# A change to a kernel

A Trainium2 kernel in raw Bass. Each change is traced through the code before it is run; then its result is given, and at the end why.

## The inputs

From the reference program:

~~~python
D_MODEL = 1024
BATCH = 1
SEQ = 512
DEPTH = 1
DEC_BATCH = 8
DEC_SEQ = 16
PAST_LEN = 512
CHUNK = 64
D_CONV = 1024
CONV_W = 3
N_RET_HEADS = 4
RET_DK = 256
RET_DV = 512
D_RET_QK = N_RET_HEADS * RET_DK
D_RET_V = N_RET_HEADS * RET_DV
D_FF = 2816
ROPE_BASE = 10000.0
LN_EPS = 1e-5
GN_EPS = 1e-6
ALPHA = (2 * DEPTH) ** 0.25
BETA = (8 * DEPTH) ** -0.25
SPLITS = (D_CONV, D_CONV, D_CONV, D_RET_QK, D_RET_QK, D_RET_V, D_RET_V, D_MODEL, D_MODEL)
D_IN = sum(SPLITS)
kernel_name = "hybrid_shortconv_retention_macaron_deepnorm_step"
_drawn_inputs = setup_inputs
def setup_inputs(seed: int = 0) -> dict:
    key = jax.random.key(seed)
    ks = jax.random.split(key, 24)
    f32 = jnp.float32
    def nrm(k, shape, scale):
        return jax.random.normal(k, shape, f32) * scale
    def gain(k):
        return 1.0 + nrm(k, (DEPTH, D_MODEL), 0.02)
    def bias(k):
        return nrm(k, (DEPTH, D_MODEL), 0.02)
    col_scale = jnp.concatenate([
        jnp.full((n,), BETA if i in (2, 5) else 1.0, f32) for i, n in enumerate(SPLITS)])
    return {
        "x_prompt": nrm(ks[0], (BATCH, SEQ, D_MODEL), 1.0),
        "x_sample": nrm(ks[1], (DEC_BATCH, DEC_SEQ, D_MODEL), 1.0),
        "cache_conv": nrm(ks[2], (DEPTH, DEC_BATCH, CONV_W - 1, D_CONV), 1.0),
        "state_ret": nrm(ks[3], (DEPTH, DEC_BATCH, N_RET_HEADS, RET_DK, RET_DV), 1.0),
        "ln1_g": gain(ks[4]),
        "ln1_b": bias(ks[5]),
        "ffn1_w_up": nrm(ks[6], (DEPTH, D_MODEL, 2 * D_FF), D_MODEL ** -0.5),
        "ffn1_w_down": nrm(ks[7], (DEPTH, D_FF, D_MODEL), BETA * D_FF ** -0.5),
        "w_in": nrm(ks[8], (DEPTH, D_MODEL, D_IN), D_MODEL ** -0.5) * col_scale,
        "conv_w": nrm(ks[9], (DEPTH, CONV_W, D_CONV), CONV_W ** -0.5),
        "w_conv_br": nrm(ks[10], (DEPTH, D_CONV, D_MODEL), BETA * D_CONV ** -0.5),
        "w_ret_br": nrm(ks[11], (DEPTH, D_RET_V, D_MODEL), BETA * D_RET_V ** -0.5),
        "w_out": nrm(ks[12], (DEPTH, D_MODEL, D_MODEL), BETA * D_MODEL ** -0.5),
        "ln2_g": gain(ks[13]),
        "ln2_b": bias(ks[14]),
        "ffn2_w_up": nrm(ks[15], (DEPTH, D_MODEL, 2 * D_FF), D_MODEL ** -0.5),
        "ffn2_w_down": nrm(ks[16], (DEPTH, D_FF, D_MODEL), BETA * D_FF ** -0.5),
        "ln3_g": gain(ks[17]),
        "ln3_b": bias(ks[18]),
    }
def setup_inputs(seed=0):
    import zlib
    import numpy as np
    out = dict(_drawn_inputs(seed))
    spreads = {}
    factors = {'ln2_g': 2.717, 'ln2_b': 2.836, 'ln3_g': 2.875, 'ln3_b': 2.903}
    for name, (base, spread) in spreads.items():
        noise = np.random.default_rng([zlib.crc32(name.encode()), seed]).standard_normal(out[name].shape)
        drawn = base * np.exp(spread * noise) if base else spread * noise
        out[name] = __import__('jax').numpy.asarray(drawn.astype(out[name].dtype))
    for name, factor in factors.items():
        out[name] = (out[name] * factor).astype(out[name].dtype)
    return out
~~~

## The kernel

This version passes the check below. Parts that the changes do not touch are left out, as marked.

~~~python
from contextlib import ExitStack
import concourse.bass as bass
import numpy as np
from concourse import mybir
D = 1024
NP, NS_, TS = 512, 8, 16
NT = NP + NS_ * TS
TT = NT // 128
PT = NP // 128
HALF = NT // 2
KT = D // 128
D_FF = 2816
# ... lines 13 to 17 left out
ALPHA = 2.0 ** 0.25
LN_EPS, GN_EPS = 1e-5, 1e-6
ROPE_BASE = 10000.0
# ... lines 21 to 32 stand in the diff
HEAD_CHUNKS = 9
SWISH_TILES = 3
GATE_UNITS = 6
CHUNKS = 2 * FFN_CHUNKS + GATE_UNITS + KT + H * HEAD_CHUNKS + KT
HEAD_BANKS = 62
# ... lines 38 to 44 stand in the diff
    return ([c for c in range(SECOND - DOWN_PARTS)] + [SECOND - DOWN_PARTS + n for n in DOWN_LATE] +
            [c for c in range(SECOND, LAST - OUT_PARTS)] + [LAST - OUT_PARTS + n for n in OUT_LATE] +
            [c for c in range(LAST, CHUNKS)])
# ... lines 48 to 50 left out
def slots():
    holds, out = [None] * NSPL, []
    for c in range(CHUNKS):
        if c in EXTRA_SLOT:
            out.append(EXTRA_SLOT[c])
            continue
        r = min(range(NSPL), key=lambda n: -1 if holds[n] is None else released(holds[n]))
        holds[r] = c
        out.append(r)
    return out
SLOTS = slots()
def slot_of(c):
    return SLOTS[c]
def used_before(c):
    earlier = [e for e in range(c) if SLOTS[e] == SLOTS[c]]
    return released(earlier[-1]) if earlier else 0
HEADS = SECOND + GATE_UNITS + KT
VALUES_BY_ACT = [HEADS + HEAD_CHUNKS * i + 3 for i in range(H)]
# ... lines 69 to 75 stand in the diff
                                                 ("s5", "gc3")))
               for what in ("cc", "ch", "q", "k") + more + ("cb",)]
QUAD_COUNT = (QUADS, len(PROJECTIONS), QUADS)
# ... lines 79 to 83 left out
def stage_of(n):
    return sum(n >= at for at in QUAD_START[1:])
# ... lines 86 to 96 left out
    return sum(is_swish(p) for p in range(q))
# ... lines 98 to 102 left out
    return sum(is_spilled(p) for p in range(parity, q, 2))
# ... lines 104 to 108 left out
    def __init__(self, at=0):
        self.at = at
# ... lines 111 to 114 left out
    def add(self, k=1):
        self.at += k
# ... lines 117 to 165 left out
HIGHS_BEFORE = {q: 1 + max(n for n, piece in enumerate(HIGH_ORDER) if piece[1] <= q) for q in range(2)}
# ... lines 167 to 173 left out
def final_bank(t, half):
    return t + 4 * half if t < PT else 8 + 4 * half
def bank_roles(b):
    return (0, 6, 7) if b == 6 else (b, (b + 1) % 8, (b + 2) % 8)
def build_layer(nc, a):
    f32, f32r = mybir.dt.float32, mybir.dt.float32r
    ALU, ACT = mybir.AluOpType, mybir.ActivationFunctionType
    ctx = ExitStack()
    with ctx:
        def sb(name, shape, dt=f32):
# ... lines 184 to 189 stand in the diff
        xl_at = (nc.sbuf_base + 31) // 32 * 32
        xl = sb("xl", [128, KT, NT], f32r)
        assert xl_at == xh_at + 4 * KT * NT
        raw_at = (nc.sbuf_base + 31) // 32 * 32
        raw = sb("raw", [128, NSPL, D])
        wl = nc.alloc_sbuf_tensor_at("wl", [128, NSPL, D], f32r, offset=raw_at)
        wh = sb("wh", [128, NSPL, D], f32r)
# ... lines 197 to 199 left out
        rt = sb("rt", [128, 4, TT + 1])
        convw = sb("convw", [128, 3, KT])
        ones = sb("ones", [128, HALF], f32r)
# ... lines 203 to 209 left out
        class Region:
            def __init__(self, at=slab):
                self.at = at
            def take(self, name, shape, dt=f32):
                at = self.at
                self.at += -(-4 * int(np.prod(shape[1:])) // 32) * 32
                assert self.at <= end, (name, self.at, end)
                return nc.alloc_sbuf_tensor_at(name, shape, dt, offset=at)
            def level_with(self, other_at):
                self.at += (other_at - self.at) % LEVEL
# ... lines 220 to 236 left out
        x_first = Region(h_at).take("x_first", [128, 2, KT, HALF])
# ... lines 238 to 271 left out
        on = Region(hm.at).take("on", [128, 5, DV])
# ... lines 273 to 276 left out
        rope = Region(hm.at).take("rope", [128, 2, NT])
        sk = Region(og_at)
        k4 = [sk.take(n, [128, DK], f32r) for n in ("k4h", "k4l")]
        sv = Region(hm.at + 2 * 4 * NT)
        v4 = [sv.take(n, [128, DV], f32r) for n in ("v4h", "v4l")]
        sg = hm.take("sg", [128, 4, NT])
        z_kept = Region(sums_at).take("z_kept", [128, TT, D])
        y = Region(sums_at).take("y", [128, TT, D])
        squares = t32[:, :, 0:D]
        cm = Region(sums_at)
        zh, zl = cm.take("zh", [128, KT, NT], f32r), cm.take("zl", [128, KT, NT], f32r)
        xt = Region(sums_at + 4 * 16 * HALF)
        xt.level_with(xh_at)
        t_at = [xt.at + 16 * HALF * n for n in range(4)]
        raw_x, wl_x, wh_x = [], [], []
        for n, (raw_at, hi_at) in enumerate(((t_at[1], t_at[2]), (t_at[0], t_at[3]))):
# ... lines 293 to 310 stand in the diff
        chain_full, chain_copied = sem("chain_full"), sem("chain_copied")
        y_full = sem("y_full")
        c22_made, quad_summed = sem("c22_made"), sem("quad_summed")
        sig_made, h_summed, h_hi = sem("sig_made"), sem("h_summed"), sem("h_hi")
        t_summed, t_hi, t_ready = sem("t_summed"), sem("t_hi"), sem("t_ready")
        chunk_used = sem("chunk_used")
        psum_full, psum_free = sem("psum_full"), sem("psum_free")
        x_in = [sem(f"x_in{n}") for n in range(len(X_PIECES))]
        consts_in, z_in, ln_in, table_in, rope_in, cache_in = (
            sem(n) for n in ("consts_in", "z_in", "ln_in", "table_in", "rope_in", "cache_in"))
        gate_made, gates_saved = sem("gate_made"), sem("gates_saved")
        spilled = [sem(f"spilled{i}") for i in range(2)]
        last_gates_saved, mix_saved = sem("last_gates_saved"), sem("mix_saved")
        gate_c_in = [sem(f"gate_c_in{i}") for i in range(KT // 2)]
        conv_made, conv_hi = sem("conv_made"), sem("conv_hi")
# ... lines 326 to 329 left out
        act_done = sem("act_done")
        x_ready = sem("x_ready")
# ... lines 332 to 348 left out
        ones_made = sem("ones_made")
        block = ctx.enter_context(nc.Block())
        def cols(k, w, of):
            return of[:, k * w:(k + 1) * w]
# ... lines 353 to 376 left out
        def gated_parts(n):
            dp, pt = (n // 2, n % 2) if n < 4 else (n - 4, None)
            dvs = slice(2 * dp, 2 * dp + 2)
            if n < 4:
                def part(t):
                    return t[:, dvs, 256 * pt:256 * pt + 256].rearrange("p k (t r) -> p t k r", t=2)
                tmp = ogt[:, 512 * pt:512 * pt + 512].rearrange("p (t k r) -> p t k r", t=2, k=2)
                return part(ogh), part(ogl), tmp, part(sg)
            at = 1024 if n == 4 else 0
            return (ogh[:, dvs, NP:NT], ogl[:, dvs, NP:NT],
                    ogt[:, at:at + 256].rearrange("p (k r) -> p k r", k=2), sg[:, dvs, NP:NT])
# ... lines 388 to 391 left out
        def slot_free(engine, c):
            if c == CHUNKS - 1:
                engine.wait_ge(chain_full, chained(QUAD_START[2] + QUADS - 1, P7))
            elif c == FIRST_IN_DEAD[0]:
                engine.wait_ge(chain_full, chained(QUADS - 1, P7))
            elif c in FIRST_IN_DEAD:
# ... lines 398 to 403 stand in the diff
            def load(n):
                for _ in range(n):
                    c = ck.at
                    r = slot_of(c)
                    slot_free(sync, c)
                    sync.dma_start(w_raw(r), a["weights"][c]).then_inc(raw_loaded[r], 16)
                    ck.add()
            def load_quad(stage):
# ... lines 412 to 414 left out
                for part, what in ((0, S3), (1, A22)):
                    slot = 2 * (n % NQRAW) + part
                    if n >= NQRAW:
                        sync.wait_ge(quad_ready, operand(n - NQRAW, what))
                    sync.dma_start(qraw[:, slot, :], a["quads"][2 * n + part]).then_inc(quad_loaded[slot], 16)
                qk.add()
            def load_x(n):
                half, ks = X_PIECES[n]
                f = slice(ks[0], ks[-1] + 1)
# ... lines 424 to 442 stand in the diff
                    load(1)
                    for _ in range(3):
                        load_quad(2 * k)
                    load(1)
            def spill(q):
# ... lines 448 to 450 left out
                if is_gate(q):
                    sync.wait_ge(gate_made, gates_made(q))
                    at = 2 * int(what[2])
                    dst = a["gate_c" if what[1] == "c" else "gate_r"][:, at:at + 2, :]
                elif is_swish(q):
                    sync.wait_ge(swish_made, swishes(q + 1))
                    (h0, m0), (h1, m1) = swish_tiles(int(what[1]))
                    dst = (a["swish"][h0, :, m0:m1 + 1, :] if h0 == h1 else
                           a["swish"][h0:h1 + 1, :, m0, :].rearrange("h p c -> p h c"))
                else:
                    sync.wait_ge(psum_free, PROJ_BANKS + 3 * (q + 1))
                    dst = a["qk"][j, "qk".index(what)]
                sync.dma_start(dst, tiles_of(ctp[q % 2])).then_inc(spilled[q % 2], 16)
            def projections():
                load(4)
                fourth = SECOND + FIRST_UNITS - 1
                sync.wait_ge(raw_loaded[slot_of(fourth)], 16 * loads_of_slot(fourth))
                sync.wait_ge(hi_loaded[slot_of(fourth)], 16 * high_loads_of_slot(fourth))
# ... lines 469 to 490 left out
            def head_loads(i):
                load(HEAD_CHUNKS - 2)
                sync.wait_ge(psum_full, HEADS_BANKS + i * HEAD_BANKS + U_O0 + 1)
# ... lines 494 to 506 left out
            sync.wait_ge(psum_full, HEADS_BANKS + (H - 1) * HEAD_BANKS + U_T)
# ... lines 508 to 524 left out
            sync.dma_start(cols(1, 512, y_rows(TT - 1)), cols(1, 512, y[:, TT - 1, :])).then_inc(y_out, 16)
            assert (ck.at, qk.at) == (CHUNKS, sum(QUAD_COUNT))
        @block.gpsimd
        def _(pool):
            ck, hk, qk = Count(FIRST_HI), Count(FIRST_HI), Count()
            def high(n):
                while hk.at < min(n, CHUNKS):
                    c = hk.at
                    r = slot_of(c)
                    if c not in BY_ACT:
                        slot_free(pool, c)
                        pool.dma_start(w_hi(r), a["weights"][c]).then_inc(hi_loaded[r], 16)
                    hk.add()
            def low():
# ... lines 539 to 541 left out
                pool.wait_ge(raw_loaded[r], 16 * loads_of_slot(c))
# ... lines 543 to 572 left out
            def ffn(k):
# ... lines 574 to 632 left out
        def _(pe):
            ck, bk, hr, zr, hd, kc = (Count() for _ in range(6))
            owed = [False]
            def mm(out, lhs, rhs, start, stop, adds=False):
                ins = nc.tensor.matmul(out, lhs, rhs, start=start, stop=stop, skip_group_check=adds)
                if owed[0]:
                    owed[0] = False
                    ins.then_inc(chunk_used, 1)
                return ins
            def mm3(out, lhs, rhs, start, stop, adds=False):
                mm(out, lhs[1], rhs[0], start, False, adds)
                mm(out, lhs[0], rhs[1], False, False, adds)
                return mm(out, lhs[0], rhs[0], False, stop, adds)
# ... lines 646 to 650 left out
                return b
            def chunk():
                s = slot_of(ck.at)
# ... lines 654 to 661 stand in the diff
                    mm(ps[:, b, 0:HALF], ones[:, 0:128], ones[:, :], True, True)
            def unit(w_of, x_hi, x_lo, kts, x_wait=None):
                b = bank(2)
                for half in range(2):
                    c = slice(half * HALF, (half + 1) * HALF)
                    for k in range(kts):
                        if x_wait:
                            x_wait(half, k)
                        last = mm3(ps[:, (b + half) % 8, 0:HALF], w_of(k), (x_hi[:, k, c], x_lo[:, k, c]),
                                   k == 0, k == kts - 1)
                    last.then_inc(psum_full, 1)
            def by_halves(own, w_ofs, x, kts, before_half, chunk_each=False, before_unit=None,
                          before_k=None):
                for half in range(2):
                    before_half(half)
                    c = slice(half * HALF, (half + 1) * HALF)
                    for u, w_of in enumerate(w_ofs):
                        if before_unit:
                            before_unit(half, u)
                        for k in range(kts):
                            if before_k:
                                before_k(half, u, k)
                            last = mm3(ps[:, (own + 2 * u) % 8 + half, 0:HALF], w_of(k),
                                       (x[0][:, k, c], x[1][:, k, c]), k == 0, k == kts - 1)
                        if half == 1:
                            last.then_inc(psum_full, 2)
                            owed[0] = chunk_each
            def unit_of_chunk(x_hi=xh, x_lo=xl, x_wait=None):
                s = chunk()
                unit(lambda k: (cols(k, 128, w_hi(s)), cols(k, 128, w_lo(s))), x_hi, x_lo, KT, x_wait)
                owed[0] = True
            def natural(n_chunks, l_hi, l_lo, before=None, led=None):
                b0 = bk.at - LEAD if led is not None else bk.at
                def product(s, k, t):
# ... lines 696 to 698 left out
                    last = mm3(ps[:, (b0 + t) % 8, :], (l_hi[:, k, tok], l_lo[:, k, tok]),
                               (cols(kk, 512, w_hi(s)), cols(kk, 512, w_lo(s))),
                               k == 0, k == 2 * n_chunks - 1)
                    if k == 2 * n_chunks - 1:
                        last.then_inc(psum_full, 1)
# ... lines 704 to 712 left out
            def out_products():
                b0 = bk.at
                done = {}
                def product(s, half, k, t):
# ... lines 717 to 721 left out
                    last = mm3(ps[:, (b0 + at) % 8, :], (xh[:, k, tok], xl[:, k, tok]),
                               (cols(kk, 512, w_hi(s)), cols(kk, 512, w_lo(s))), n == 1, n == KT)
                    if n == KT:
                        last.then_inc(psum_full, 1)
# ... lines 726 to 747 left out
            def last_products(b0, bank_of, freed):
                done = {(t, 0): 2 for t in range(LEAD)}
                def product(s, half, k, t):
# ... lines 751 to 754 left out
                    last = mm3(ps[:, (b0 + bank_of(t, half)) % 8, :], (hh[:, k, tok], hl[:, k, tok]),
                               (cols(kk, 512, w_hi(s)), cols(kk, 512, w_lo(s))), n == 1, n == 4)
                    if n == 4:
                        last.then_inc(psum_full, 1)
# ... lines 759 to 801 left out
            def first_down():
                slots, b0 = [], bk.at
                def product(n, t, k):
                    tok = slice(t * 128, (t + 1) * 128)
                    last = mm3(ps[:, (b0 + n * TT + t) % 8, :], (hh[:, k, tok], hl[:, k, tok]),
                               (cols(k, 512, w_hi(slots[n])), cols(k, 512, w_lo(slots[n]))), k == 0, k == 1)
                    if k == 1:
                        last.then_inc(psum_full, 1)
# ... lines 810 to 834 left out
            def product(bank_at, slot, x, start):
                for k in range(4):
                    last = mm3(ps[:, bank_at, 0:HALF], (cols(k, 128, wqh[:, slot, :]), cols(k, 128, wql[:, slot, :])),
# ... lines 838 to 850 left out
            def quad(n):
# ... lines 852 to 872 left out
                elif stage_of(n) == 1:
                    unit_of_chunk()
# ... lines 875 to 879 left out
                product(x, SLOT[A22], t4, False).then_inc(chain_full, 1)
                pe.wait_ge(c22_made, n + 1)
# ... lines 882 to 901 stand in the diff
                    if g:
                        for q in range(4):
# ... lines 904 to 908 left out
                    elif g < len(GROUPS) - 1:
# ... lines 910 to 912 left out
                    else:
                        (last_down if first else final_down)(led, h0)
                    hr.add(tiles)
            def to_T(pieces):
                for t, q in pieces:
# ... lines 918 to 924 left out
                    for k in range(4):
                        last = nc.tensor.transpose(cols(k, 128, ps[:, transposed_bank(b, t, q), :]),
                                                   cols(4 * q + k, 128, z[:, t, :]), ident[:, :])
                        if owed[0]:
                            owed[0] = False
                            last.then_inc(chunk_used, 1)
                    last.then_inc(psum_full, 1)
# ... lines 932 to 935 left out
            def first_units():
                own, kept = bk.at, (zr.at - EARLY) * 2
                used = []
                def products(u, half, k, which, start, stop):
                    s, c = used[u], slice(half * HALF, (half + 1) * HALF)
                    w_part, x_part = which
                    w_of, x_of = (w_hi(s), w_lo(s))[w_part], (xh, xl)[x_part]
                    return mm(ps[:, (own + 2 * u + half) % 8, 0:HALF], cols(k, 128, w_of), x_of[:, k, c], start, stop)
# ... lines 944 to 955 left out
                pe.wait_ge(hi_loaded[s0], 16 * high_loads_of_slot(ck.at))
                for q in range(2):
                    ks = range(4 * q, 4 * q + 4)
# ... lines 959 to 969 left out
                for u in range(1, FIRST_UNITS - 1):
# ... lines 971 to 973 left out
                    else:
                        pe.wait_ge(psum_free, own - 10)
# ... lines 976 to 981 left out
                pe.wait_ge(hi_loaded[s], 16 * high_loads_of_slot(ck.at))
# ... lines 983 to 990 left out
                for u in range(FIRST_UNITS):
                    pe.wait_ge(x_kept, kept + 2 * EARLY + u + 1)
                    for k in range(KT):
# ... lines 994 to 997 left out
                        last = products(u, 1, k, (0, 0), False, k == KT - 1)
                    last.then_inc(psum_full, 2)
                    owed[0] = True
            def transposed(srcs, done=True):
                b = bank()
                for k, src in enumerate(srcs):
                    last = nc.tensor.transpose(cols(k, 128, ps[:, b, :]), src, ident[:, :])
# ... lines 1005 to 1011 left out
            def state_products(group, slots):
                for bb in slots:
                    kc.add()
                    pe.wait_ge(keys_masked, kc())
                    for d in range(2):
                        b = bank()
                        last = mm(ps[:, b, :], km[:, bb, d * 128:(d + 1) * 128],
                                  vp[:, (4 * group + bb) // 2, :], True, True)
                    last.then_inc(psum_full, 2)
            def cross(group, i):
# ... lines 1022 to 1031 left out
                for bb in range(4):
                    s = SC0[4] + 16 * (4 * group + bb)
                    last = mm(ps[32 * bb:32 * bb + 32, b, :], sc[:, s:s + 32], vs[:, :], False, True)
                last.then_inc(psum_full, 1)
            def head(i):
# ... lines 1037 to 1041 left out
                for j in range(TT):
# ... lines 1043 to 1046 left out
                    for d in range(2):
                        last = mm3(ps[:, b, at:at + n], (kh[:, d, kt], kl[:, d, kt]),
# ... lines 1049 to 1054 left out
                for t in range(PT):
                    b = bank()
                    for j in range(t + 1):
                        c = SC0[j] + (t - j) * 128
                        last = mm3(ps[:, b, :], (sch[:, c:c + 128], scl[:, c:c + 128]),
                                   (vh[:, j, :], vl[:, j, :]), j == 0, j == t)
                    last.then_inc(psum_full, 1)
# ... lines 1062 to 1070 left out
                for d in range(2):
                    b = bank()
                    c = slice(d * 128, (d + 1) * 128)
                    for j in range(PT):
                        last = mm3(ps[:, b, :], (knh[:, j, c], knl[:, j, c]), (vh[:, j, :], vl[:, j, :]),
                                   j == 0, j == PT - 1)
                    last.then_inc(psum_full, 1)
# ... lines 1078 to 1098 left out
            def projections():
# ... lines 1100 to 1104 left out
                unit_of_chunk(zh, zl, lambda half, k: pe.wait_ge(conv_ready, k + 1))
# ... lines 1106 to 1108 left out
            pe.wait_ge(consts_in, 32)
# ... lines 1110 to 1119 left out
        def _(act):
            bk, root, ad, sn, hi, kept = (Count() for _ in range(6))
            roles, merged = {}, {}
            def result(ins):
                ad.add()
                ins.then_inc(act_done, 1)
            def copy(out, in_, **kw):
                return nc.scalar.activation(out, in_, ACT.Copy, **kw)
            def full(n=1):
                b = bk.at % 8
                bk.add(n)
                act.wait_ge(psum_full, bk())
                return b
            def ln_load(k):
                act.dma_start(lng[:, :], a[f"ln{k}_g"].to_broadcast([128, D])).then_inc(ln_in, 16)
                act.dma_start(lnb[:, :], a[f"ln{k}_b"].to_broadcast([128, D])).then_inc(ln_in, 16)
            def quad_hi_part(n, what):
# ... lines 1137 to 1145 left out
                copy(quad_slot(wqh, what), quad_source(n, what)).then_inc(quad_hi, 1)
            def chain_copy(n, product, out, **kw):
                act.wait_ge(chain_full, chained(n, product))
                copy(out, ps[:, roles[n][0], 0:HALF], **kw).then_inc(chain_copied, 1)
            def first_copy(n):
                chain_copy(n, P1, pu[:, n % 2, 0, :])
            def plain_hi(n):
                act.wait_ge(plain_summed, n + 1)
                result(copy(hh[:, n % 2, :], h32[:, :]))
            def x_hi_parts(stage, js=range(4)):
                for j in js:
                    t = T_HIGH_ORDER[j]
                    act.wait_ge(t_summed, 4 * stage + j + 1)
                    copy(th[:, t, :], t32[:, t, :]).then_inc(t_hi, 1)
# ... lines 1160 to 1166 stand in the diff
                bk.add(2)
                if ffn == 0:
                    quad_hi_part(n, A11)
# ... lines 1170 to 1172 left out
                plain_hi(2 * ffn)
                if ffn:
                    x_hi_parts(2, range(1, 4))
                if ffn == 0:
                    for what in (A12, S3, A22, S4):
                        quad_hi_part(n, what)
                act.wait_ge(psum_free, bk())
# ... lines 1180 to 1188 stand in the diff
                    act.dma_start(odd_even[:, :], a["odd_even"]).then_inc(consts_in, 16)
                    act.dma_start(convw[:, :, :], a["conv_w"]).then_inc(cache_in, 16)
                    act.dma_start(cache[:, :, :, :], a["cache"]).then_inc(cache_in, 16)
            def gate(n):
                if stage_of(n) == 1:
# ... lines 1194 to 1197 left out
                    elif is_swish(local(n)):
# ... lines 1199 to 1210 left out
                else:
                    at = 2 * (m // 2 % 2)
                    act.wait_ge(h_summed, m // 2 + 1)
                    copy(by_tile(hh[:, at:at + 2, :]), c).then_inc(h_hi, 1)
# ... lines 1215 to 1246 left out
            def ffn(k):
# ... lines 1248 to 1267 left out
            def high_part(t, q, b):
                part = slice(4 * q, 4 * q + 4), slice(t * 128, (t + 1) * 128)
                copy(xh[:, part[0], part[1]], four(ps[:, b, :])).then_inc(x_high, 1)
            def natural_part(t, q, b):
                part = slice(4 * q, 4 * q + 4), slice(t * 128, (t + 1) * 128)
                kept.add()
                act.wait_ge(x_low, kept())
                copy(xin[:, part[0], part[1]], four(ps[:, b, :])).then_inc(x_kept, 1)
            def to_T(pieces):
                early = pieces is EARLY_PIECES
                at = bk.at
                banks = {piece: transposed_bank((at + n) % 8, *piece) for n, piece in enumerate(pieces)}
                for n, piece in enumerate(HIGH_ORDER if early else pieces):
                    act.wait_ge(psum_full, at + pieces.index(piece) + 1)
                    high_part(*piece, banks[piece])
                    if early and n + 1 == HIGHS_BEFORE[0]:
                        natural_part(*LOW_ORDER[0], banks[LOW_ORDER[0]])
# ... lines 1285 to 1311 stand in the diff
            act.wait_ge(chunk_split, FFN_CHUNKS - FIRST_HI)
            ln_load(1)
            roots_and_to_T(1)
            act.wait_ge(consts_in, 32)
# ... lines 1316 to 1319 left out
            def table_load(i):
                act.dma_start(ht[:, :], one(a["tables"][bass.ds(i, 1)].rearrange("o p k -> p o k"))
                              ).then_inc(table_in, 16)
            def qk_load(i):
                for n, raw_tile in enumerate((q_raw, k_raw)):
# ... lines 1325 to 1328 left out
            def projections():
# ... lines 1330 to 1335 left out
                for k in range(KT):
                    act.wait_ge(conv_made, k // 2 + 1)
                    copy(zh[:, k, :], yr[:, k, :]).then_inc(conv_hi, 1)
                for m in range(2):
                    unit_gate(tiles_of(ccbuf)[:, m, :])
                for m in range(0, KT, 2):
# ... lines 1342 to 1344 left out
                    if m == 0:
                        act.dma_start(cos[:, :], a["cos"]).then_inc(rope_in, 16)
                        act.dma_start(sin[:, :], a["sin"]).then_inc(rope_in, 16)
# ... lines 1348 to 1354 left out
            def merge_hi(ms):
                for m in ms:
                    act.wait_ge(merged_sum, m + 1)
                    copy(xh[:, m, :], yr[:, m, :]).then_inc(merged_hi, 1)
# ... lines 1359 to 1373 left out
            def chunk_hi_part(c):
                r = slot_of(c)
                act.wait_ge(raw_loaded[r], 16 * loads_of_slot(c))
                copy(w_hi(r), w_raw(r)).then_inc(hi_made, 1)
            def head(i):
# ... lines 1379 to 1391 left out
                act.wait_ge(table_in, i * 16 + 16)
# ... lines 1393 to 1496 left out
        def _(dve):
# ... lines 1498 to 1512 left out
            def tt(out, x, y, op):
                return V.tensor_tensor(out, x, y, op)
# ... lines 1515 to 1643 left out
            def quad(n):
# ... lines 1645 to 1668 left out
                tt(c[:, 3, :], pu[:, n % 2, 2, :], ps[:, w, 0:HALF], ALU.subtract).then_inc(c22_made, 1)
# ... lines 1670 to 1678 left out
                tt(c[:, 0:2, :], pu[:, n % 2, 0:2, :], ps[:, y:y + 2, 0:HALF], ALU.add).then_inc(psum_free, banks_of(n))
# ... lines 1680 to 1705 left out
            def query(i):
                step(split(qh[:, :, :], ql[:, :, :], rot[:, :, :]))
                dve.wait_ge(table_in, i * 16 + 16)
                for d in range(2):
                    step(tt(qx[:, d, 0:128], rot[:, d, NP:NT], ht[:, HT_Q:HT_Q + 128], ALU.mult))
            def projections():
# ... lines 1712 to 1722 left out
                dve.wait_ge(cache_in, 32)
# ... lines 1724 to 1731 left out
                for m in range(KT):
# ... lines 1733 to 1736 left out
                    if m == KT - 3:
                        step(V.memset(qx[:, :, 128:144], 0.0))
                        step(V.memset(sc[:, 1408:1424], 0.0))
                        dve.wait_ge(rope_in, 32)
                        rotate_query(0)
                        query(0)
            def ffn(k):
                n = QUAD_START[2 * k]
                if k == 0:
# ... lines 1746 to 1752 stand in the diff
                    x_sum(2, 0)
                    plain_tile(0, sums_inside=True)
                    x_lo_parts(2, range(1))
# ... lines 1756 to 1765 stand in the diff
                down(0.5 / ALPHA, 1, range(TT - 2))
                quad_lo_part(n, A22)
                quad_lo_part(n, S4)
# ... lines 1769 to 1778 left out
            def down(scale, half, tiles=range(TT), residual=z):
                for t in tiles:
                    b = full()
                    zt = cols(half, 512, z[:, t, :])
# ... lines 1783 to 1785 left out
            def ask_root(c0, c1, eps, per=None):
                var = mv[:, c0:c1, 1]
                root.add()
                if per is None:
                    V.tensor_scalar(rt[:, 0, c0:c1], var, eps, None, ALU.add).then_inc(root_asked, 1)
                else:
                    V.tensor_scalar(rt[:, 0, c0:c1], var, per, eps, ALU.mult, ALU.add).then_inc(root_asked, 1)
# ... lines 1793 to 1825 left out
            def end_stage(k, scale, residual=z):
# ... lines 1827 to 1839 left out
                dve.wait_ge(ln_in, 32 * k)
# ... lines 1841 to 1864 left out
            def last_norm(scale):
# ... lines 1866 to 1887 left out
                dve.wait_ge(ln_in, 32 * 3)
                for t in range(TT - 1):
# ... lines 1890 to 1893 left out
                    if t == ADDED - 1:
                        inv_deviation_of(range(ADDED))
                        V.memset(rt[:, 3, TT:TT + 1], 0.0).then_inc(scaled, 1)
# ... lines 1897 to 1904 left out
                scale_and_bias(TT - 1, (slice(0, 512), slice(512, D)))
# ... lines 1906 to 1909 left out
            def to_T(pieces):
                early = pieces is EARLY_PIECES
                at = bk.at
                for t, q in LOW_ORDER if early else pieces:
# ... lines 1914 to 1916 left out
                    dve.wait_ge(psum_full, at + n + 1)
                    dve.wait_ge(x_high, highs(xc(), (t, q)))
                    part = slice(4 * q, 4 * q + 4), slice(t * 128, (t + 1) * 128)
                    tt(xl[:, part[0], part[1]], ps[:, b, :].rearrange("p (a b) -> p a b", a=4),
                       xh[:, part[0], part[1]].bitcast(f32), ALU.subtract).then_inc(x_low, 1)
# ... lines 1922 to 1941 stand in the diff
            step(V.memset(vp[96:128, :, :].bitcast(f32), 0.0))
            step(V.memset(kp[96:128, :, :].bitcast(f32), 0.0))
            def normalise(b, c, out):
                V.tensor_scalar(out, ps[:, b, :], mv[:, c, 0:1], rt[:, 2, c:c + 1],
                                ALU.subtract, ALU.mult).then_inc(psum_free, 1)
            def signal_head():
                after()
                V.memset(rt[:, 3, 5:6], 0.0).then_inc(head_ready, 1)
# ... lines 1950 to 1963 left out
            def head(i):
# ... lines 1965 to 1997 left out
                for t in (PT, *range(PT)):
                    hi, lo = (knh[:, t, :], knl[:, t, :]) if t < PT else (k4[0][:, :], k4[1][:, :])
                    last = split(hi, lo, kd[:, t, :])
                    if t == PT:
                        last.then_inc(k4_made, 1)
# ... lines 2003 to 2016 left out
                for half in range(2):
                    act_result()
                    s, b = cols(half, HALF, sg[:, SWISH_TILES, :]), full()
                    tt(s, ps[:, b, 0:HALF], s, ALU.mult).then_inc(psum_free, 1)
# ... lines 2021 to 2133 left out
    half = DK // 2
# ... lines 2135 to 2157 left out
def weight_chunks(ffn1_up, ffn1_down, w_in, w_conv, w_ret, w_out, ffn2_up, ffn2_down):
# ... lines 2159 to 2166 left out
    def ffn(up, down):
# ... lines 2168 to 2181 left out
    for first, units in (("gc", (0, 1)), ("gr", (0, 1, 6, 7))):
# ... lines 2183 to 2191 left out
    for half in range(2):
# ... lines 2193 to 2240 left out
~~~

## The check

Each version is built for the chip and then run in the instruction-level simulator with its race detector on. The run must end, and the outputs must be finite and agree with the reference within bounds. A version can fail by a data race, a semaphore race, a deadlock, NaN or inf, wrong values, a read of memory that it has not written, or a refusal by the build. The simulator fills memory that was never written with NaN and refuses most reads of bytes that still belong to an earlier tile. The race detector takes semaphore waits and drains, with what follows from them, as order. Queue order serves between TensorE's matmuls and transposes, except in the row-tile case below; on another engine it does not order a compute instruction's write after an earlier compute instruction's read, whatever the distance. It also counts as data races, when nothing orders them, two engines on one PSUM bank and 32-partition quadrant, reads included; two matmuls from different row tiles of one tiling mode into one bank and quadrant; and two Pool instructions in which different Q7 cores both read or both write the same 16 partitions, the cores being counted from each operand's start partition. A wait on an engine's compute instruction covers its earlier compute instructions. Most reads of SBUF or PSUM bytes last written under another tensor's name are refused, padding included.

## Change 1, to the kernel above

~~~diff
--- before.py
+++ after.py
@@ -21,12 +21,13 @@
 EARLY = 3
 FIRST_UNITS = 4
 FIRST_HI = 4
-IDLE_START = 24
+IDLE_START = 16
 LEVEL = 512
 ADDED = 2
 LEAD = 1
 X_PIECES = [(half, range(k, k + 2)) for half in range(2) for k in range(0, KT, 2)]
 NSPL = 3
+FIRST_PARTS = [(0, (0,)), (0, (1, 2)), (0, (3,))] + [(j, us) for j in range(1, KT // 2) for us in ((0, 1, 2), (3,))]
 FFN_CHUNKS = 4 + FT
 QUADS = 2 * PAIRS
 NQRAW = 2
@@ -38,7 +39,7 @@
 SECOND, LAST = FFN_CHUNKS, CHUNKS - FFN_CHUNKS
 DOWN_PARTS, OUT_PARTS = 4, KT // 2 + 1
 DOWN_LATE, OUT_LATE = (3, 0, 2, 1), (1, 0, 3, 4, 2)
-EXTRA_SLOT = {SECOND - 1: NSPL, SECOND: NSPL,
+EXTRA_SLOT = {FIRST_UNITS - 1: NSPL + 2, SECOND - 1: NSPL, SECOND: NSPL,
               LAST - OUT_PARTS + 1: NSPL, LAST - OUT_PARTS + 2: NSPL + 1, LAST + 1: NSPL, CHUNKS - 1: NSPL}
 FIRST_IN_DEAD = (SECOND - 1, LAST - OUT_PARTS + 1, LAST - OUT_PARTS + 2)
 def release_order():
@@ -69,7 +70,7 @@
 OUT_BY_ACT = list(range(LAST - OUT_PARTS + 2, LAST))
 BY_ACT = VALUES_BY_ACT + OUT_BY_ACT
 def loads_of_slot(c):
-    return sum(SLOTS[e] == SLOTS[c] for e in range(c + 1))
+    return sum(SLOTS[e] == SLOTS[c] for e in range(FIRST_HI, c + 1))
 def high_loads_of_slot(c):
     return sum(SLOTS[e] == SLOTS[c] and e not in BY_ACT for e in range(FIRST_HI, c + 1))
 PROJECTIONS = [(what, j) for j, more in enumerate((("s0", "s1", "gc1"), ("s2", "s3", "gr1"), ("s4", "gc2", "gr2"),
@@ -184,6 +185,7 @@
             return ctx.enter_context(nc.sbuf_tensor(name, shape, dt))
         def sem(name):
             return ctx.enter_context(nc.semaphore(name))
+        z_at = (nc.sbuf_base + 31) // 32 * 32
         z = sb("z", [128, TT, D])
         xh_at = (nc.sbuf_base + 31) // 32 * 32
         xh = sb("xh", [128, KT, NT], f32r)
@@ -293,18 +295,25 @@
             raw_x.append(Region(raw_at).take(f"raw_x{n}", [128, D]))
             wl_x.append(Region(raw_at).take(f"wl_x{n}", [128, D], f32r))
             wh_x.append(Region(hi_at).take(f"wh_x{n}", [128, D], f32r))
+        raw_x.append(z[:, PT - 1, :])
+        wl_x.append(Region(z_at + 4 * D * (PT - 1)).take("wl_f", [128, D], f32r))
+        wh_x.append(Region(z_at + 4 * D * PT).take("wh_f", [128, D], f32r))
         def w_raw(s):
             return raw[:, s, :] if s < NSPL else raw_x[s - NSPL][:, :]
         def w_hi(s):
             return wh[:, s, :] if s < NSPL else wh_x[s - NSPL][:, :]
         def w_lo(s):
             return wl[:, s, :] if s < NSPL else wl_x[s - NSPL][:, :]
+        def first_part(plain, beside, n):
+            j, us = FIRST_PARTS[n]
+            c = slice(256 * j, 256 * j + 256)
+            return beside[2][:, c] if us == (FIRST_UNITS - 1,) else plain[:, us[0]:us[-1] + 1, c]
         ps = ctx.enter_context(nc.psum_tensor("ps", [128, 8, 512], f32))
         raw_loaded = [sem(f"raw_loaded{i}") for i in range(NSPL + 2)]
         hi_loaded = [sem(f"hi_loaded{i}") for i in range(NSPL + 2)]
         chunk_split = sem("chunk_split")
-        first_half_loaded = sem("first_half_loaded")
-        first_hi, first_low, hi_made = sem("first_hi"), sem("first_low"), sem("hi_made")
+        first_loaded = [sem(f"first_loaded{n}") for n in range(len(FIRST_PARTS))]
+        lead_hi, first_hi, first_low, hi_made = (sem(n) for n in ("lead_hi", "first_hi", "first_low", "hi_made"))
         quad_loaded = [sem(f"quad_loaded{i}") for i in range(2 * NQRAW)]
         pool_sums, later_sums = sem("pool_sums"), sem("later_sums")
         quad_hi, quad_ready = sem("quad_hi"), sem("quad_ready")
@@ -398,6 +407,12 @@
                 engine.wait_ge(psum_full, HEADS_BANKS + H * HEAD_BANKS)
             elif used_before(c):
                 engine.wait_ge(chunk_used, used_before(c))
+        def load_first(engine, n):
+            j, us = FIRST_PARTS[n]
+            src = a["weights"][us[0]:us[-1] + 1, :, 256 * j:256 * j + 256].rearrange("u p c -> p u c")
+            dst = first_part(raw, raw_x, n)
+            engine.dma_start(dst.rearrange("p (u c) -> p u c", u=1) if len(us) == 1 and us[0] == FIRST_UNITS - 1 else dst,
+                             src).then_inc(first_loaded[n], 16)
         @block.sync
         def _(sync):
             ck, qk = Count(), Count()
@@ -424,19 +439,17 @@
                 sync.dma_start(x_first[:, half, f, :], a["x_T"][:, half, f, :]).then_inc(x_in[n], 16)
             def ffn(k):
                 if k == 0:
-                    load_x(0)
-                    load_x(1)
-                    load_x(3)
-                    load_x(5)
-                    load_x(7)
-                    ck.add()
-                else:
-                    load(1)
-                load(2)
-                if k == 0:
+                    for j in range(KT // 2):
+                        load_x(j)
+                        load_first(sync, 2 * j + 1)
+                    for n in range(KT // 2, len(X_PIECES)):
+                        load_x(n)
+                    ck.add(FIRST_UNITS)
                     load_quad(0)
                     load_quad(0)
-                load(3)
+                else:
+                    load(FIRST_UNITS)
+                load(2)
                 for g in range(1, len(GROUPS)):
                     load(2)
                     load_quad(2 * k)
@@ -654,8 +667,6 @@
                 ck.add()
                 if ck() > FIRST_HI:
                     pe.wait_ge(chunk_split, ck(-FIRST_HI))
-                elif ck() > 1:
-                    pe.wait_ge(first_low, ck(1))
                 return s
             def idle_products(n, b):
                 for _ in range(n):
@@ -882,20 +893,53 @@
                 pe.wait_ge(quad_ready, operand(n, S4))
                 product(w, SLOT[S4], b22, False).then_inc(psum_full, banks_of(n))
                 return led
-            def x_piece(half, k):
-                for n, (h, ks) in enumerate(X_PIECES):
-                    if (half, k) == (h, ks[0]):
-                        pe.wait_ge(x_ready, n + 1)
-                if half == 0 and k % 4 == 0:
-                    pe.wait_ge(first_low, k // 4 + 1)
+            def opening_units():
+                own = bk.at
+                bk.add(2 * FIRST_UNITS)
+                def products(u, half, k, passes):
+                    w, x, c = (w_hi(slot_of(u)), w_lo(slot_of(u))), (xh, xl), slice(half * HALF, (half + 1) * HALF)
+                    for w_part, x_part in passes:
+                        last = mm(ps[:, (own + 2 * u + half) % 8, 0:HALF], cols(k, 128, w[w_part]),
+                                  x[x_part][:, k, c], k == 0 and (w_part, x_part) == passes[0] and start[0],
+                                  k == KT - 1 and (w_part, x_part) == (0, 0))
+                    return last
+                all_three = ((1, 0), (0, 1), (0, 0))
+                start = [True]
+                pe.wait_ge(lead_hi, 1)
+                pe.wait_ge(act_done, 1)
+                for k in range(2):
+                    products(0, 0, k, ((0, 0),))
+                start[0] = False
+                pe.wait_ge(first_low, 1)
+                for k in range(2):
+                    products(0, 0, k, ((1, 0),))
+                pe.wait_ge(x_ready, 1)
+                for k in range(2):
+                    products(0, 0, k, ((0, 1),))
+                start[0] = True
+                for n, (j, us) in enumerate(FIRST_PARTS):
+                    if n == 0:
+                        continue
+                    pe.wait_ge(x_ready, j + 1)
+                    pe.wait_ge(first_low, n + 1)
+                    for u in us:
+                        for k in range(2 * j, 2 * j + 2):
+                            products(u, 0, k, all_three)
+                for u in range(FIRST_UNITS):
+                    ck.add()
+                    for k in range(KT):
+                        if u == 0 and k % 2 == 0:
+                            pe.wait_ge(x_ready, KT // 2 + k // 2 + 1)
+                        last = products(u, 1, k, all_three)
+                    last.then_inc(psum_full, 2)
+                    owed[0] = True
             def ffn(first):
                 if not first:
                     first_units()
                 if first:
                     pe.wait_ge(ones_made, 1)
                     idle_products(IDLE_START, 0)
-                for u in range(FIRST_UNITS if first else 0):
-                    unit_of_chunk(x_wait=x_piece if u == 0 else None)
+                    opening_units()
                 n = 0 if first else QUAD_START[2]
                 for g, tiles in enumerate(GROUPS):
                     led = None
@@ -1160,7 +1204,6 @@
             def window(ffn):
                 if ffn == 0:
                     x_hi_parts(0)
-                    first_hi_part(3)
                 n = QUAD_START[2 * ffn]
                 b = full(2)
                 result(nc.scalar.activation(two(sig[:, :]), pair(b), ACT.Sigmoid))
@@ -1180,9 +1223,12 @@
                 b = full(2)
                 result(nc.scalar.activation(two(sig[:, :]), pair(b), ACT.Sigmoid))
                 if ffn == 0:
-                    act.dma_start(z[:, 0:PT, :], a["x_prompt"].rearrange("(t p) d -> p t d", p=128)).then_inc(z_in, 16)
+                    act.dma_start(z[:, 0:PT - 1, :], a["x_prompt"][0:NP - 128, :].rearrange("(t p) d -> p t d", p=128)
+                                  ).then_inc(z_in, 16)
+                plain_hi(2 * ffn + 1)
+                if ffn == 0:
+                    act.dma_start(z[:, PT - 1, :], a["x_prompt"][NP - 128:NP, :]).then_inc(z_in, 16)
                     act.dma_start(z[:, PT, :], a["x_sample"]).then_inc(z_in, 16)
-                plain_hi(2 * ffn + 1)
                 bk.add(2 + 2 * TT)
                 if ffn == 0:
                     act.dma_start(ident[:, :], a["ident"]).then_inc(consts_in, 16)
@@ -1285,27 +1331,22 @@
                 for piece in LOW_ORDER[1:] if early else pieces:
                     natural_part(*piece, banks[piece])
                 bk.add(len(pieces))
-            for part, loaded in ((slice(0, D // 2), first_half_loaded), (slice(D // 2, D), raw_loaded[slot_of(0)])):
-                act.dma_start(raw[:, slot_of(0), part], a["weights"][0][:, part]).then_inc(loaded, 16)
-            for n in range(2, len(X_PIECES), 2):
-                half, ks = X_PIECES[n]
-                f = slice(ks[0], ks[-1] + 1)
-                act.dma_start(x_first[:, half, f, :], a["x_T"][:, half, f, :]).then_inc(x_in[n], 16)
-            def first_hi_part(c, part=slice(0, D)):
-                if (c, part.stop) == (0, D // 2):
-                    act.wait_ge(first_half_loaded, 16)
-                else:
-                    act.wait_ge(raw_loaded[c % NSPL], 16 * (c // NSPL + 1))
-                copy(wh[:, c % NSPL, part], raw[:, c % NSPL, part]).then_inc(first_hi, 1)
+            load_first(act, 0)
+            load_first(act, 2)
+            act.wait_ge(ones_made, 1)
+            copy(rt[:, 1, TT:TT + 1], ones[:, 0:1].bitcast(f32))
+            for n in range(4, len(FIRST_PARTS), 2):
+                load_first(act, n)
+            def first_hi_part(n):
+                act.wait_ge(first_loaded[n], 16)
+                copy(first_part(wh, wh_x, n), first_part(raw, raw_x, n)).then_inc(first_hi, 1)
             for n, (half, ks) in enumerate(X_PIECES):
                 c, f = slice(half * HALF, (half + 1) * HALF), slice(ks[0], ks[-1] + 1)
                 act.wait_ge(x_in[n], 16)
                 result(copy(xh[:, f, c], x_first[:, half, f, :]))
-                if n == 0:
-                    first_hi_part(0, slice(0, D // 2))
-                    first_hi_part(0, slice(D // 2, D))
-            first_hi_part(1)
-            first_hi_part(2)
+                if half == 0:
+                    first_hi_part(2 * n + 1)
+                    first_hi_part(2 * n + 2)
             ffn(0)
             for what in (A11, S12, A12, S3, A22, S4):
                 quad_hi_part(PROJ, what)
@@ -1746,7 +1787,6 @@
                     x_sums(0)
                     second_sum(n)
                     fourth_sum(n)
-                    first_low_part(3, 5)
                     plain_tile(0)
                     x_lo_parts(0, range(2))
                 else:
@@ -1756,10 +1796,11 @@
                 plain_tile(1)
                 x_lo_parts(2 * k, range(2 - k, 4))
                 hr.add(2)
-                dve.wait_ge(z_in, 32)
+                dve.wait_ge(z_in, 16)
                 down(0.5 / ALPHA, 0, range(2))
                 quad_lo_part(n, A11)
                 quad_lo_part(n, S12)
+                dve.wait_ge(z_in, 48)
                 down(0.5 / ALPHA, 0, range(2, TT))
                 quad_lo_part(n, A12)
                 quad_lo_part(n, S3)
@@ -1922,20 +1963,24 @@
                 bk.add(len(pieces))
             def highs(low, piece):
                 return low if piece in LATE_PIECES else (low - 1) // (2 * TT) * 2 * TT + HIGH_ORDER.index(piece) + 1
-            def first_low_part(c, made, part=slice(0, D)):
-                dve.wait_ge(first_hi, made)
-                tt(wl[:, c % NSPL, part], raw[:, c % NSPL, part], wh[:, c % NSPL, part].bitcast(f32),
+            def first_low_part(n):
+                if n:
+                    dve.wait_ge(first_hi, n)
+                else:
+                    dve.wait_ge(lead_hi, 1)
+                tt(first_part(wl, wl_x, n), first_part(raw, raw_x, n), first_part(wh, wh_x, n).bitcast(f32),
                    ALU.subtract).then_inc(first_low, 1)
             V.memset(ones[:, :].bitcast(f32), 1.0).then_inc(ones_made, 1)
+            dve.wait_ge(first_loaded[0], 16)
+            V.tensor_copy(first_part(wh, wh_x, 0), first_part(raw, raw_x, 0)).then_inc(lead_hi, 1)
+            first_low_part(0)
             for n, (half, ks) in enumerate(X_PIECES):
                 c, f = slice(half * HALF, (half + 1) * HALF), slice(ks[0], ks[-1] + 1)
                 act_result()
                 tt(xl[:, f, c], x_first[:, half, f, :], xh[:, f, c].bitcast(f32), ALU.subtract).then_inc(x_ready, 1)
-                if n == 0:
-                    first_low_part(0, 1, slice(0, D // 2))
-                    first_low_part(0, 2, slice(D // 2, D))
-            first_low_part(1, 3)
-            first_low_part(2, 4)
+                if half == 0:
+                    first_low_part(2 * n + 1)
+                    first_low_part(2 * n + 2)
             ffn(0)
             end_stage(1, 0.5 / ALPHA)
             projections()
~~~

### Trace

1. Hunks in order.
 - Constants: `IDLE_START` goes from 24 to 16. `FIRST_PARTS` has 3+6=9 entries.
 - `EXTRA_SLOT` sends chunk 3 to slot 5. `loads_of_slot` counts from chunk 4.
 - `z_at` is added. `raw_x[2]` is `z[:, PT - 1, :]`, and `wl_f` lies on the same bytes. `wh_f` lies on z tile 4.
 - Semaphores: `first_loaded[0..8]` and `lead_hi` replace `first_half_loaded`.
 - `load_first`: new DMA helper. Sync `ffn`: load order and counts.
 - PE: the `first_low` wait leaves `chunk()`, and `opening_units` replaces the four units.
 - ACT: part 3's split leaves `window`, the z load becomes three DMAs, and the opening is rewritten.
 - DVE: the z wait is split into 16 and 48, and the opening is rewritten.

2. Slots. Chunks 0, 1 and 2 take slots 0, 1 and 2, and chunk 3 takes 5. Chunk 4 then goes to slot 0, the earliest released, and waits `used_before` = 1. `raw_loaded` has only 5 members; is `raw_loaded[5]` ever indexed? Sync does `ck.add(FIRST_UNITS)` and never calls `load` for chunk 3, while the Pool counters start at `FIRST_HI` = 4. The printed lines never index it. Sync counts are 4 skipped + `load(2)` = 6 for k=0 and 4+2 = 6 for k=1, as 1+2+3 was before.

3. Opening loads. Sync issues parts 1, 3, 5, 7 and x pieces 0 to 7. ACT issues 0, 2, then `range(4, 9, 2)` = 4, 6, 8. All nine parts and all eight pieces are issued once, each on its own semaphore. Shapes: n=1 gives [128,2,256] on both sides, n=0 gives [128,1,256], and n=2 is a 2-D z slice viewed with u=1, also [128,1,256]. Columns 256j hold k=2j and 2j+1, which are the columns PE uses.

4. Split order. Part 0: DVE copies to `wh`, raises `lead_hi`, waits on it, then subtracts in place. For n≥1, ACT raises `first_hi` in the order 1, 2, ..., 8, so `dve.wait_ge(first_hi, n)` covers part n. DVE raises `first_low` to 1, then 2 and 3 after piece 0, up to 9 after piece 3. PE waits n+1, which matches. Could ACT and DVE wait in a ring? ACT's only wait on DVE there is `ones_made`, raised by DVE's first instruction. DVE waits for `act_done`, which ACT raises after each piece. No ring exists.

5. PE accumulation. Idle products use bank 0 and PE alone touches it. With own=0, the first product at k=0 pass (0,0) has start; k=1 and the next two pass sets have `start[0]` false. For n=1, u=1 at k=0 starts bank 2 with (1,0). For n=3, k is 2 and 3, so there is no start. The middle and last parts only add. Half 1 starts banks 1, 3, 5 and 7 at k=0 and stops at k=7. Eight banks hold eight groups, none sharing a bank. Each `then_inc(psum_full, 2)` comes after both halves, totalling 8 as before. `wait_ge(act_done, 1)` covers xh piece 0; later `x_ready` waits j+1 and 5 to 8 cover the rest.

6. Chunk release. `owed[0]` after unit u makes the next product raise `chunk_used`. The Trainium skill's TensorE page says MATMULs complete in program order, so all reads of chunk 0 are finished at count 1. Reloading slot 0 is therefore after PE's reads, and after ACT's and DVE's through `first_low`.

7. The dummy ACT copy reads `ones` after `ones_made` and writes `rt[:, 1, 5]`, an in-bounds column of a six-column row. It does not call `result`, so `act_done` counts keep their meaning. No printed line reads that column of row 1.

8. z as chunk storage. `wl_f` at `z_at + 4*D*3` matches tile 3, and `wh_f` matches tile 4, within z's five tiles. Both are written before PE reads them: by ACT under `wh_f`, by DVE under `wl_f`. Can the reload of tiles 3 and 4 overtake PE's unit 3? ACT issues those DMAs after `plain_hi(1)`, which waits `plain_summed` 2; that sum needs unit 3's product. The body of `plain_tile` is left out, but the dependency on both units is inherent to it. Tiles 0 to 2 never held weights. The reload also writes under z's name, so the later name check is met.

9. The three z DMAs and `z_in`. DMA A writes `z[:, 0:PT - 1, :]`, B writes tile 3, C writes tile 4, each with `.then_inc(z_in, 16)`. ACT issues A, then `plain_hi(1)`, then B and C. DVE does `wait_ge(z_in, 16)`, reads z tiles 0 and 1 in `down(..., range(2))`, then `wait_ge(z_in, 48)`. The old code had two DMAs and one wait for the full 32. Is 16 certain to mean A?

10. `plain_hi(1)` waits for DVE's sums, not for A. No printed ACT line waits on `z_in` between A and B. Could B instead be held until DVE passed its wait? `plain_summed` 2 comes from `plain_tile(1)`, which stands before `dve.wait_ge(z_in, 16)`, so B and C may be in flight when that wait is evaluated. The shared ACT queue does not help: the DMA page says completion is not FIFO per issuing engine, and that two DMAs in flight on one semaphore can satisfy a wait before the earlier one has landed. B's 16, or a mixture, can meet the threshold. This one does not close.

11. Consequence: the wait at 16 can be met by increments of A, B or C, so it does not identify A's data. The second wait at 48 is the full total and is sound, but tiles 0 and 1 have been read by then. The other printed loads either have a semaphore of their own (`x_in`, `first_loaded`) or are waited for at a full total (`consts_in` 32, `cache_in` 32).

12. Forecast. Chunk placement, splitting, accumulation and release all close. The remaining fault is `dve.wait_ge(z_in, 16)` against three unordered DMAs on one semaphore. It holds in the ordering whatever the timings, and should be reported as a semaphore race; the unordered read of z tiles 0 and 1 behind it is the secondary form.

Verdict before the run: it fails with a semaphore race (chance of passing: 9 in 100).

### Result

The version failed with a semaphore race.

~~~text
SemaphoreRace: DVE (I-16803) waits for semaphore $155 z_in >= 16, which can be met by Activation (I-14055) (incremented it to 16) and also by Activation (I-14059) (incremented it to 48): on hardware the wait may pass after either.
~~~

## Trying a fix

Steps 9 to 11 found this fault. I-16803 is DVE's wait `z_in >= 16`; I-14055 is the load of tiles 0 to 2, and I-14059 the last reload, ending at 48. Both reloads must follow the first load's increment; waiting on ACT needs no new semaphore.

~~~diff
--- before.py
+++ after.py
@@ -1228,4 +1228,5 @@
                 plain_hi(2 * ffn + 1)
                 if ffn == 0:
+                    act.wait_ge(z_in, 16)
                     act.dma_start(z[:, PT - 1, :], a["x_prompt"][NP - 128:NP, :]).then_inc(z_in, 16)
                     act.dma_start(z[:, PT, :], a["x_sample"]).then_inc(z_in, 16)
~~~

Only the first load can meet ACT's new wait, since both reloads are issued behind it. Their increments therefore follow the increments that DVE's wait for 16 counts, and 48 stays the full total. The first load waits for nothing that comes later on ACT, so no ring arises. The remaining risk is a data race on the borrowed z tiles or on `rt` that the first message hid; the printed order speaks against it. Chance of passing: 85 in 100.

The patched version passed the check.

The pass confirms that holding both reloads behind the first load removes the reported race in the simulator; the patched version was not run on a chip. The patch cures the fault with more order than needed: the late loads no longer overlap the first, and ACT's later instructions wait too. "Both reloads must follow" is too strong, since a semaphore for the first load alone would leave them free. The check reported no other fault in the patched version.

## Why change 1 failed

A wait for at least a count must not be one that an uncounted increment can help to meet, unless that increment is ordered after the wait or after the increments that the wait counts. The rule comes from the message, and the Trainium skill's DMA page warns of the same thing. The kernel before had `dve.wait_ge(z_in, 32)`, the full total of its two DMAs, which only both together could meet.

A chip could be harmed: each engine posts its own +1, so early completions of a late DMA can fill the count while tiles 0 and 1 are partly stale. That is not run.

The trace in hindsight. The forecast was right, and by the real cause: steps 9 and 10 decided it.

Step 11 is false in "either have a semaphore of their own" or "are waited for at a full total". `dve.wait_ge(ln_in, 32 * k)` and `act.wait_ge(table_in, i * 16 + 16)` wait at running values of shared semaphores. Neither was reported, and the patched version keeps them.

Step 5 gives a false reason for k=1 in "have `start[0]` false": `start[0] = False` stands after that loop, so `start[0]` is still true there, and it is the test `k == 0` that keeps k=1 from starting. Its conclusion, that only k=0 starts the group, holds.

Step 2 relied on the unprinted body of `released`, and step 8 on the unprinted `plain_tile`. The pass of the patched version supports their conclusions in the simulator. The secondary unordered read of z tiles 0 and 1 is gone there too.

To carry over. When a load is split into several DMAs so that a reader can start early, check that each partial wait has a semaphore that no later DMA can raise before the DMAs it counts have landed or the wait has passed.
